# A change to a kernel

A Trainium2 kernel in raw Bass. Each change is traced through the code before it is run; then its result is given, and at the end why.

## The inputs

From the reference program:

~~~python
D_MODEL = 1024
BATCH = 1
SEQ = 1024
DEPTH = 2
N_MIXERS = 2
N_ATTN_LAYERS = (DEPTH + 1) // 2
N_MLSTM_LAYERS = DEPTH // 2
ATTN_HEADS = 16
ATTN_HEAD_DIM = D_MODEL // ATTN_HEADS
DILATION_PATTERNS = ((128, 1), (512, 4), (2048, 16))
N_GROUPS = len(DILATION_PATTERNS)
ATTN_GROUP_WIDTH = ATTN_HEADS * ATTN_HEAD_DIM
ATTN_IN_WIDTH = 3 * N_GROUPS * ATTN_GROUP_WIDTH
REL_BUCKETS = 32
REL_MAX_DISTANCE = 2048
MLSTM_HEADS = 4
MLSTM_V_DIM = D_MODEL // MLSTM_HEADS
MLSTM_QK_DIM = MLSTM_V_DIM // 2
MLSTM_CHUNK = 64
CONV_WIDTH = 4
MLSTM_QK_WIDTH = 2 * MLSTM_HEADS * MLSTM_QK_DIM
MLSTM_VW = MLSTM_HEADS * MLSTM_V_DIM
MLSTM_IN_WIDTH = MLSTM_QK_WIDTH + MLSTM_VW + D_MODEL + 2 * MLSTM_HEADS
D_FF = 4 * D_MODEL
EPS = 1e-6
kernel_name = "hybrid_dilated_attn_mlstm_trunk"
_drawn_inputs = setup_inputs
def setup_inputs(seed: int = 0) -> dict:
    key = jax.random.key(seed)
    ks = jax.random.split(key, 20)
    f32 = jnp.float32
    res_scale = (2.0 * DEPTH) ** -0.5
    nrm = lambda k, shape, sc: jax.random.normal(k, shape, f32) * sc
    f_bias = jnp.linspace(3.0, 6.0, MLSTM_HEADS, dtype=f32)
    gate_bias = jnp.concatenate([
        nrm(ks[9], (N_MLSTM_LAYERS, MLSTM_HEADS), 0.1),
        f_bias[None] + nrm(ks[10], (N_MLSTM_LAYERS, MLSTM_HEADS), 0.1)], axis=-1)
    return {
        "x": nrm(ks[0], (BATCH, SEQ, D_MODEL), 1.0),
        "mixer_norm": 1.0 + nrm(ks[1], (DEPTH, D_MODEL), 0.02),
        "mlp_norm": 1.0 + nrm(ks[2], (DEPTH, D_MODEL), 0.02),
        "rel_bias": nrm(ks[3], (REL_BUCKETS, N_GROUPS, ATTN_HEADS), 0.5),
        "attn_w_in": nrm(ks[4], (N_ATTN_LAYERS, D_MODEL, ATTN_IN_WIDTH), D_MODEL ** -0.5),
        "attn_q_gain": 1.0 + nrm(ks[5], (N_ATTN_LAYERS, N_GROUPS, ATTN_HEAD_DIM), 0.02),
        "attn_k_gain": 1.0 + nrm(ks[6], (N_ATTN_LAYERS, N_GROUPS, ATTN_HEAD_DIM), 0.02),
        "attn_w_out": nrm(ks[7], (N_ATTN_LAYERS, ATTN_GROUP_WIDTH, D_MODEL), ATTN_GROUP_WIDTH ** -0.5 * res_scale),
        "mlstm_w_in": nrm(ks[8], (N_MLSTM_LAYERS, D_MODEL, MLSTM_IN_WIDTH), D_MODEL ** -0.5),
        "mlstm_gate_bias": gate_bias,
        "mlstm_conv_w": nrm(ks[11], (N_MLSTM_LAYERS, CONV_WIDTH, MLSTM_QK_WIDTH), CONV_WIDTH ** -0.5),
        "mlstm_conv_b": nrm(ks[12], (N_MLSTM_LAYERS, MLSTM_QK_WIDTH), 0.02),
        "mlstm_out_gain": 1.0 + nrm(ks[13], (N_MLSTM_LAYERS, MLSTM_HEADS, MLSTM_V_DIM), 0.02),
        "mlstm_w_out": nrm(ks[14], (N_MLSTM_LAYERS, MLSTM_VW, D_MODEL), MLSTM_VW ** -0.5 * res_scale),
        "mlp_w_in": nrm(ks[15], (DEPTH, D_MODEL, D_FF), D_MODEL ** -0.5),
        "mlp_w_out": nrm(ks[16], (DEPTH, D_FF, D_MODEL), D_FF ** -0.5 * res_scale),
    }
def setup_inputs(seed=0):
    import zlib
    import numpy as np
    out = dict(_drawn_inputs(seed))
    spreads = {}
    factors = {'mixer_norm': 7.587,
     'mlp_norm': 3.364,
     'attn_q_gain': 8.0,
     'attn_k_gain': 8.0,
     'mlstm_conv_b': 200.0,
     'mlstm_out_gain': 186.36}
    for name, (base, spread) in spreads.items():
        noise = np.random.default_rng([zlib.crc32(name.encode()), seed]).standard_normal(out[name].shape)
        drawn = base * np.exp(spread * noise) if base else spread * noise
        out[name] = __import__('jax').numpy.asarray(drawn.astype(out[name].dtype))
    for name, factor in factors.items():
        out[name] = (out[name] * factor).astype(out[name].dtype)
    return out
~~~

## The kernel

This version passes the check below. Parts that the changes do not touch are left out, as marked.

~~~python
import math
from contextlib import ExitStack, contextmanager
import numpy as np
import concourse.bass as bass
from concourse import mybir
F32 = mybir.dt.float32
F32R = mybir.dt.float32r
ALU = mybir.AluOpType
ACT = mybir.ActivationFunctionType
AX = mybir.AxisListType
P = 128
DM = 1024
SEQ = 1024
KT = DM // P
TT = SEQ // P
HALF = 512
EPS = 1e-6
GROUPS = ((128, 1), (512, 4), (2048, 16))
NG = len(GROUPS)
HEADS = 16
HD = DM // HEADS
PAIRS = HEADS // 2
SECTIONS = PAIRS * NG
# ... lines 24 to 48 left out
def split_matmul(pe, out, a_hi, a_lo, b_hi, b_lo, first, last):
    pe.matmul(out, a_hi, b_hi, start=first, stop=False)
    pe.matmul(out, a_hi, b_lo, start=False, stop=False)
    return pe.matmul(out, a_lo, b_hi, start=False, stop=last)
def perm_view(ap, g, width):
    if g == 0:
        return ap
    return ap.rearrange("p (i r) -> p r i", r=GROUPS[g][1])
def perm_dest(buf, g, t0, width):
    if g == 0:
        return buf[:, t0:t0 + width]
    d = GROUPS[g][1]
    if g == 1:
        n, i0 = t0 // HALF, (t0 % HALF) // d
        return buf.rearrange("p (r n i) -> p r n i", r=d, n=2)[:, :, n, i0:i0 + width // d]
    return buf.rearrange("p (r i) -> p r i", r=d)[:, :, t0 // d:(t0 + width) // d]
# ... lines 65 to 79 left out
    def sem(name):
        made.append(nc.alloc_semaphore(name=prefix + name))
        return made[-1]
# ... lines 83 to 89 left out
        self.x_tiles, self.total, self.ring, self.wait_final = x_tiles, total, ring, wait_final
        self.squared, self.accumulated = sem("squared"), sem("accumulated")
    def square(self, act, n):
        for half in range(2):
# ... lines 94 to 100 left out
        for half in range(2):
# ... lines 102 to 111 left out
        self.x_tiles, self.rstd, self.ones, self.ring, self.banks = x_tiles, total, ones, ring, banks
        self.hT_hi, self.hT_lo, self.gain_dram = hT_hi, hT_lo, gain_dram
# ... lines 114 to 132 left out
    def wait_all(self, eng):
        eng.wait_ge(self.even_lo, KT)
        eng.wait_ge(self.odd_lo, KT)
# ... lines 136 to 172 left out
        sb = lambda n, s, d=F32: ctx.enter_context(nc.sbuf_tensor(n, s, d))
        sem = ctx.enter_context(phase_semaphores(nc, "const_"))
# ... lines 175 to 177 left out
        ps = ctx.enter_context(nc.psum_tensor("bias_ps", [HEADS, NG, HALF], F32))
# ... lines 179 to 220 left out
    for st in range(LAST_SUPER + 1):
        for j in range(TT):
            step(st, j)
# ... lines 224 to 235 stand in the diff
        sb = lambda n, s, d=F32: ctx.enter_context(nc.sbuf_tensor(n, s, d))
        ps = lambda n, s: ctx.enter_context(nc.psum_tensor(n, s, F32))
        sem = ctx.enter_context(phase_semaphores(nc, "at_"))
        W3 = 3 * P
        raw = sb("raw", [P, 4, W3])
        w_hi = sb("w_hi", [P, 2, KT, W3], F32R)
        w_lo = sb("w_lo", [P, 2, KT, W3], F32R)
        gains = sb("gains", [P, 2, NG])
        qk_hi = sb("qk_hi", [P, 2, 2, SEQ], F32R)
        qk_lo = sb("qk_lo", [P, 2, 2, SEQ], F32R)
        v_hi = sb("v_hi", [P, 3, P], F32R)
        v_lo = sb("v_lo", [P, 3, P], F32R)
        sq = sb("sq", [P, 2 * P])
        qkn = sb("qkn", [P, 2, 2 * P])
        ss = sb("ss", [P, 4])
        var = sb("var", [P, 4])
        rs = sb("rs", [P, 4])
        held = sb("held", [P, 1])
        minus_half = sb("minus_half", [P, 4])
        bias = [sb(f"bias{g}", [P, 2, 2 * P if g < 2 else P]) for g in range(NG)]
        pT_hi = sb("pT_hi", [P, 2, 2 * P], F32R)
        pT_lo = sb("pT_lo", [P, 2, 2 * P], F32R)
# ... lines 258 to 266 stand in the diff
        grown = sb("grown", [64, NG, 2, 16])
        part = sb("part", [64, NG, 2, 16])
# ... lines 269 to 291 stand in the diff
        compact_in = [sem(f"compact_in{g}") for g in range(2)]
        merge, diff_done, grown_done, share_done = sem("merge"), sem("diff_done"), sem("grown_done"), sem("share_done")
        share_out, wbc_in = sem("share_out"), [sem(f"wbc_in{i}") for i in range(2)]
        y_step, y_out = sem("y_step"), sem("y_out")
        set_done, half_set = sem("set_done"), sem("half_set")
        norm = NormInput(nc, ctx, "attn", sem, buffers.x_tiles, total, norm_gain, ones,
                         [ring[:], qkn[:].rearrange("p a c -> p (a c)"), bias[1][:].rearrange("p h k -> p (h k)")], [ps_p, ps_o], hT_hi, hT_lo)
        block = ctx.enter_context(nc.Block())
        def has_unit(st, j, back):
            return TT <= TT * st + j - back < TT * (SECTIONS + 1)
# ... lines 302 to 307 stand in the diff
        def _(sp):
            norm.load(sp)
            sp.dma_start(gains[0:HD, 0, :], q_gain).then_inc(gains_in, 16)
            sp.dma_start(gains[HD:P, 0, :], q_gain).then_inc(gains_in, 16)
            sp.dma_start(gains[0:HD, 1, :], k_gain).then_inc(gains_in, 16)
            sp.dma_start(gains[HD:P, 1, :], k_gain).then_inc(gains_in, 16)
            for n in range(TT + 4):
                if n >= 4:
                    sp.wait_ge(w_lo_done, n - 3)
                sp.dma_start(raw[:, n % 4], wqkv[n]).then_inc(raw_in[n % 4], 16)
# ... lines 318 to 323 stand in the diff
                if j == 2 and st < SECTIONS:
                    g, pair = st % NG, st // NG
                    if st >= NG:
                        sp.wait_ge(neg_done, TT * N - 2 * TT)
                    if st == 1:
                        norm.wait_all(sp)
# ... lines 330 to 364 left out
                if j == 0 and st >= 5 and (st - 5) % NG == 0:
                    pair = (st - 5) // NG
# ... lines 367 to 370 left out
                if j == 5 and st >= 5 and (st - 5) % NG == 0:
                    pair, par = (st - 5) // NG, ((st - 5) // NG) % 2
                    sp.wait_ge(y_step, 5 * pair + 5)
                    sp.dma_start(yT_dram[pair], o_raw[0][:, par, :]).then_inc(y_out, 16)
            run_supersteps(step)
            sp.wait_ge(y_out, 16 * PAIRS)
        @block.tensor
        def _(pe):
            def step(st, j):
                N = st
# ... lines 381 to 471 stand in the diff
        def _(act):
            def hi_part(n, slot, par, k):
                act.copy(w_hi[:, par, k, :], raw[:, slot, :]).then_inc(w_hi_done, 1)
            act.wait_ge(set_done, 2)
            norm.roots(act)
            for k in range(KT):
                act.wait_ge(raw_in[k % 4], 16 * (k // 4 + 1))
# ... lines 479 to 481 left out
            norm.wait_all(act)
            def step(st, j):
                N = st
# ... lines 485 to 537 stand in the diff
                        b0 = 0 if has_prev(sec % NG, u) else 1
# ... lines 539 to 563 stand in the diff
            dve.memset(bias[2][64:P, :, 64:P], MASKED).then_inc(set_done, 1)
            dve.wait_ge(gains_in, 64)
            dve.tensor_scalar(gains[:, 0, :], gains[:, 0, :], HD ** -0.5, None, ALU.mult).then_inc(set_done, 1)
            def step(st, j):
# ... lines 568 to 602 stand in the diff
                        b0 = 0 if has_prev(sec % NG, u) else 1
# ... lines 604 to 643 stand in the diff
                    base = 10 * pair
                    if j == 1:
                        dve.wait_ge(exp_done, TT * st - TT)
# ... lines 647 to 705 left out
        def _(pool):
            def lo_part(slot, par, k):
                pool.tensor_tensor(w_lo[:, par, k, :], raw[:, slot, :], w_hi[:, par, k, :].bitcast(F32),
                                   ALU.subtract).then_inc(w_lo_done, 1)
            pool.memset(minus_half[:], -0.5).then_inc(half_set, 1)
            for k in range(KT):
                pool.wait_ge(w_hi_done, k + 1)
                lo_part(k % 4, 0, k)
                if k % 4 == 3:
                    norm.odd_low(pool, k // 4)
            pool.wait_ge(half_set, 1)
# ... lines 717 to 725 stand in the diff
                        pool.wait_ge(qkn_done, T)
                    pool.tensor_tensor(rs[:], var[:], minus_half[:], ALU.pow).then_inc(rs_done, 1)
            run_supersteps(step)
class WeightStream:
    RAW = 2
    def __init__(self, nc, ctx, sem, name, pieces, done_at):
        self.pieces, self.done_at = pieces, done_at
        self.raw = ctx.enter_context(nc.sbuf_tensor(f"{name}_raw", [P, self.RAW, DM], F32))
        self.hi = ctx.enter_context(nc.sbuf_tensor(f"{name}_w_hi", [P, 2, DM], F32R))
        self.lo = ctx.enter_context(nc.sbuf_tensor(f"{name}_w_lo", [P, 2, DM], F32R))
        self.raw_in = [sem(f"raw_in{i}") for i in range(self.RAW)]
# ... lines 737 to 749 left out
    def low(self, pool, n):
        pool.wait_ge(self.hi_done, n + 1)
        pool.tensor_tensor(self.lo[:, n % 2, :], self.raw[:, n % self.RAW, :], self.hi[:, n % 2, :].bitcast(F32),
                           ALU.subtract).then_inc(self.lo_done, 1)
    def ready(self, pe, n):
        pe.wait_ge(self.lo_done, n + 1)
    def block(self, n, k):
        cols = slice(k * P, (k + 1) * P)
        return self.hi[:, n % 2, cols], self.lo[:, n % 2, cols]
    def row(self, n, kk):
# ... lines 760 to 765 stand in the diff
VW = DV + 1
OG_SLOTS = 6
def half_cols(half):
    return slice(half * HALF, (half + 1) * HALF)
class Mixer:
    def __init__(self, nc, ctx, qk, v1, gates, og_dram, gate_w, conv_w, conv_b):
# ... lines 772 to 778 stand in the diff
        self.g_lo = sb("g_lo", [P, KT, 2 * MH], F32R)
        self.cw = sb("cw", [P, QK_PIECES, CONV])
        self.cb = sb("cb", [P, QK_PIECES])
# ... lines 782 to 786 left out
    sb = lambda n, s, d=F32: ctx.enter_context(nc.sbuf_tensor(f"{name}_{n}", s, d))
    return (sb("hid_hi", [P, KT, SEQ], F32R), sb("hid_lo", [P, KT, SEQ], F32R), sb("positive", [P, 2, HALF]),
            sb("squared", [P, HALF]), sb("squares", [P, 2, HALF]))
# ... lines 790 to 792 left out
        sb = lambda n, s, d=F32: ctx.enter_context(nc.sbuf_tensor(f"{name}_{n}", s, d))
        sem = ctx.enter_context(phase_semaphores(nc, f"{name}_"))
# ... lines 795 to 846 left out
        hid_hi, hid_lo, positive, squared, squares = hid
# ... lines 848 to 851 left out
        ps = [ctx.enter_context(nc.psum_tensor(f"{name}_ps{i}", [P, HALF], F32)) for i in range(8)]
# ... lines 853 to 1217 left out
def mlstm_cell_phase(nc, ones, ident, gates, gate_bias, qk, v1, og_dram, yT):
    with ExitStack() as ctx:
        sb = lambda n, s, d=F32: ctx.enter_context(nc.sbuf_tensor(f"mc_{n}", s, d))
        psum = lambda n, s: ctx.enter_context(nc.psum_tensor(f"mc_{n}", s, F32))
        sem = ctx.enter_context(phase_semaphores(nc, "mc_"))
# ... lines 1223 to 1245 left out
        W = sb("W", [P, MH, P])
# ... lines 1247 to 1258 left out
        ps_s = psum("ps_s", [P, HALF])
# ... lines 1260 to 1269 left out
        E_done, scored, k_turned, W_done, W_turned = sem("E_done"), sem("scored"), sem("k_turned"), sem("W_done"), sem("W_turned")
        WT_done, kw_done, within, from_state, grown = sem("WT_done"), sem("kw_done"), sem("within"), sem("from_state"), sem("grown")
# ... lines 1272 to 1463 left out
            def outputs(c):
                dve.wait_ge(tail, 5 * c + 5)
                dve.wait_ge(og_in[c % 2], 16 * (c // 2 + 1))
                if c >= 1:
                    dve.wait_ge(y_turned, 2 * c)
                for h in range(MH):
                    dve.scalar_tensor_tensor(y[:, h * DV:(h + 1) * DV], num[:, c % 2, h, 0:DV], factor[:, h:h + 1],
                                             og[:, c % 2, h * DV:(h + 1) * DV], ALU.mult, ALU.mult).then_inc(y_done, 1)
# ... lines 1472 to 1503 left out
            def scores(c):
                cols = slice(c * P, (c + 1) * P)
                if c >= 1:
                    pe.wait_ge(W_done, c)
                for h in range(MH):
                    mm = pe.matmul(ps_s[:, h * P:(h + 1) * P], qk[:, h, cols], qk[:, MH + h, cols], start=True, stop=True)
                mm.then_inc(scored, 1)
                if c >= 1:
                    pe.wait_ge(kw_done, c)
                for h in range(MH):
                    mm = pe.transpose(ps_k[:, h * P:(h + 1) * P], qk[:, MH + h, cols], ident[:])
                mm.then_inc(k_turned, 1)
# ... lines 1516 to 1563 left out
def split_hidden(nc, name):
    with nc.sbuf_tensor(f"{name}_hT_hi", [P, KT, SEQ], F32R) as hi, nc.sbuf_tensor(f"{name}_hT_lo", [P, KT, SEQ], F32R) as lo:
        yield hi, lo
def trunk(nc, xT_in, mixer_gain, mlp_gain, rel_bias, onehot, wqkv, q_gain, k_gain, attn_wo, qk_pieces, vo_pieces,
          gate_w, gate_bias, conv_w, conv_b, out_gain, mlstm_wo, w1, w2, out):
    bias_dram = nc.dram_tensor("bias_dram", [NG, HEADS, BIAS_LEN], F32, kind="Internal").ap()
    yT_dram = nc.dram_tensor("yT_dram", [PAIRS, P, SEQ], F32, kind="Internal").ap()
    og_dram = nc.dram_tensor("og_dram", [TT, P, DM], F32, kind="Internal").ap()
# ... lines 1572 to 1577 stand in the diff
            hT_hi, hT_lo = first.enter_context(split_hidden(nc, "attn"))
            constants_phase(nc, ones, ident, rel_bias, onehot, bias_dram, xT_in, buffers.x_tiles, total)
            attention_phase(nc, ones, ident, buffers, total, mixer_gain[0], hT_hi, hT_lo, wqkv, q_gain, k_gain, bias_dram, yT_dram)
        xT = ctx.enter_context(nc.sbuf_tensor("xT", [P, KT, SEQ], F32, side="right"))
        with ExitStack() as cell:
            gates = cell.enter_context(nc.sbuf_tensor("mlstm_gates", [P, TT, 2 * MH], F32))
            with ExitStack() as dense:
                rstd = dense.enter_context(nc.sbuf_tensor("first_rstd", [P, SEQ], F32, side="right"))
                hT_lo = dense.enter_context(nc.sbuf_tensor("first_hT_lo", [P, KT, SEQ], F32R, side="right"))
                hT_hi = dense.enter_context(nc.sbuf_tensor("first_hT_hi", [P, KT, SEQ], F32R, side="right"))
                with ExitStack() as early:
                    hid = hidden_buffers(nc, early, "first")
                qk = cell.enter_context(nc.sbuf_tensor("mlstm_qk", [P, QK_PIECES, SEQ], F32))
# ... lines 1591 to 1597 left out
            mlstm_cell_phase(nc, ones, ident, gates, gate_bias, qk, v1, og_dram, yT)
        yT_scope.close()
# ... lines 1600 to 1605 stand in the diff
def stationary_pieces(w):
    return np.ascontiguousarray(w.reshape(KT, P, KT, P).transpose(2, 1, 0, 3)).reshape(KT, P, DM)
# ... lines 1608 to 1643 left out
~~~

## The check

Each version is built for the chip and then run in the instruction-level simulator with its race detector on. The run must end, and the outputs must be finite and agree with the reference within bounds. A version can fail by a data race, a semaphore race, a deadlock, NaN or inf, wrong values, a read of memory that it has not written, or a refusal by the build. The simulator fills memory that was never written with NaN and refuses most reads of bytes that still belong to an earlier tile. The race detector takes semaphore waits and drains, with what follows from them, as order. Queue order serves between TensorE's matmuls and transposes, except in the row-tile case below; on another engine it does not order a compute instruction's write after an earlier compute instruction's read, whatever the distance. It also counts as data races, when nothing orders them, two engines on one PSUM bank and 32-partition quadrant, reads included; two matmuls from different row tiles of one tiling mode into one bank and quadrant; and two Pool instructions in which different Q7 cores both read or both write the same 16 partitions, the cores being counted from each operand's start partition. A wait on an engine's compute instruction covers its earlier compute instructions. Most reads of SBUF or PSUM bytes last written under another tensor's name are refused, padding included.

## Change 1, to the kernel above

~~~diff
--- before.py
+++ after.py
@@ -224,12 +224,12 @@
 class AttentionBuffers:
     def __init__(self, nc, ctx):
         sb = lambda n, s: ctx.enter_context(nc.sbuf_tensor(n, s, F32))
-        self.vT = sb("vT", [P, 2, SEQ])
+        self.v_raw = sb("v_raw", [P, 2, SEQ])
         self.o_g0 = sb("o_g0", [P, 2, SEQ])
         self.o_g2 = sb("o_g2", [P, 1, SEQ])
         self.w_bc = sb("w_bc", [P, 2, SEQ])
         self.prob = sb("prob", [P, 2, 2, 2 * P])
-        self.x_tiles = [b[:, i, :] for b in (self.vT, self.o_g0, self.w_bc) for i in range(2)]
+        self.x_tiles = [b[:, i, :] for b in (self.v_raw, self.o_g0, self.w_bc) for i in range(2)]
         self.x_tiles += [self.o_g2[:, 0, :], self.prob[:].rearrange("p a h k -> p (a h k)")]
 def attention_phase(nc, ones, ident, buffers, total, norm_gain, hT_hi, hT_lo, wqkv, q_gain, k_gain, bias_dram, yT_dram):
     with ExitStack() as ctx:
@@ -258,9 +258,11 @@
         stat = sb("stat", [P, 2, 4 * TT])
         neg_max = sb("neg_max", [P, 2, 2 * TT])
         stat_rows = sb("stat_rows", [4 * TT, P])
-        vT, w_bc, prob = buffers.vT, buffers.w_bc, buffers.prob
+        w_bc, prob = buffers.w_bc, buffers.prob
+        v_raw = buffers.v_raw[:].rearrange("p s (u c) -> p s u c", c=P)
         o_raw = [buffers.o_g0, total[:].rearrange("p (o t) -> p o t", o=1), buffers.o_g2]
         ring = sb("ring", [P, HALF])
+        v_out = ring[:, 0:2 * P].rearrange("p (s c) -> p s c", c=P)
         compact = sb("compact", [64, NG, 2, 2, 16])
         top = sb("top", [64, 2, 16])
         diff = sb("diff", [64, NG, 2, 16])
@@ -269,23 +271,24 @@
         den = sb("den", [64, 2, 16])
         share = sb("share", [64, NG, 2, 16])
         ps_qk = [ps(f"ps_qk{i}", [P, HALF]) for i in range(2)]
-        ps_v = ps("ps_v", [P, HALF])
         ps_t = ps("ps_t", [P, HALF])
         ps_s = [ps(f"ps_s{h}", [P, HALF]) for h in range(2)]
         ps_p = ps("ps_p", [P, HALF])
         ps_o = ps("ps_o", [P, HALF])
         stat_dram = nc.dram_tensor("stat_dram", [NG, 2, 2, SEQ], F32, kind="Internal").ap()
+        v_dram = nc.dram_tensor("v_dram", [2, SEQ, P], F32, kind="Internal").ap()
         share_dram = nc.dram_tensor("share_dram", [NG, 2, SEQ], F32, kind="Internal").ap()
         raw_in = [sem(f"raw_in{i}") for i in range(4)]
         gains_in = sem("gains_in")
         bias_in = [sem(f"bias_in{g}") for g in range(NG)]
         w_hi_done, w_lo_done = sem("w_hi_done"), sem("w_lo_done")
-        qk_mm, v_mm, turned = sem("qk_mm"), sem("v_mm"), sem("turned")
+        qk_mm, turned = sem("qk_mm"), sem("turned")
         scored, p_turned, pv_done = sem("scored"), sem("p_turned"), sem("pv_done")
         squared, reduced, rs_done, qkn_done = sem("squared"), sem("reduced"), sem("rs_done"), sem("qkn_done")
         var_done = sem("var_done")
         turn_hi, turn_lo = sem("turn_hi"), sem("turn_lo")
-        vT_done = sem("vT_done")
+        v_kept, v_stored, v_in = sem("v_kept"), [sem(f"v_stored{i}") for i in range(2)], [sem(f"v_in{i}") for i in range(2)]
+        v_hi_done, v_lo_done = sem("v_hi_done"), sem("v_lo_done")
         maxed, neg_done, exp_done = sem("maxed"), sem("neg_done"), sem("exp_done")
         p_hi_done, p_lo_done, o_done = sem("p_hi_done"), sem("p_lo_done"), sem("o_done")
         rows_done, rows_out = sem("rows_done"), sem("rows_out")
@@ -302,6 +305,23 @@
         def unit(st, j, back):
             sec, u = divmod(TT * (st - 1) + j - back, TT)
             return sec, u
+        def v_loads(sec):
+            return 64 * (sec // NG) + (16, 32, 64)[sec % NG]
+        def unit_order(sec, half):
+            rows = v_dram[sec % 2, half * HALF:(half + 1) * HALF]
+            if sec % NG == 0:
+                return [(v_raw[:, sec % 2, 4 * half:4 * half + 4, :], rows.rearrange("(u p) c -> p u c", p=P))]
+            if sec % NG == 1:
+                dest = v_raw[:, sec % 2].rearrange("p (r n) c -> p r n c", n=2)[:, :, half, :]
+                return [(dest, rows.rearrange("(i r) c -> i r c", r=4))]
+            src = rows.rearrange("(i u b) c -> b i u c", b=2, u=TT)
+            return [(v_raw[64 * b + 32 * half:64 * b + 32 * half + 32, sec % 2], src[b]) for b in range(2)]
+        def halves_needed(sec, u):
+            if sec % NG == 0:
+                return {0: [0], 4: [1]}.get(u, [])
+            if sec % NG == 1:
+                return {0: [0], 1: [1]}.get(u, [])
+            return [0, 1] if u == 0 else []
         def has_prev(g, u):
             return u > 0 if g == 0 else (u % 2 == 1 if g == 1 else False)
         @block.sync
@@ -318,6 +338,22 @@
             def step(st, j):
                 N = st
                 T = TT * N + j
+                if 1 <= T <= TT * SECTIONS:
+                    sec, t = divmod(T - 1, TT)
+                    if sec >= 2 and t == 0:
+                        for half in range(2):
+                            sp.wait_ge(v_in[half], v_loads(sec - 2))
+                    sp.wait_ge(v_kept, T)
+                    sp.dma_start(v_dram[sec % 2, t * P:(t + 1) * P, :], v_out[:, t % 2, :]).then_inc(v_stored[t % 2], 16)
+                    if t % 4 == 3:
+                        if sec == 0:
+                            norm.wait_all(sp)
+                        if sec >= 2:
+                            sp.wait_ge(v_lo_done, TT * (sec - 1))
+                        for slot in range(2):
+                            sp.wait_ge(v_stored[slot], 16 * (T // 2))
+                        for dest, src in unit_order(sec, t // 4):
+                            sp.dma_start(dest, src).then_inc(v_in[t // 4], 16)
                 if TT * st + j + 12 < TT * SECTIONS:
                     sp.wait_ge(w_lo_done, T + 9)
                     sp.dma_start(raw[:, j % 4], wqkv[T + 12]).then_inc(raw_in[j % 4], 16)
@@ -381,91 +417,98 @@
                 T = TT * N + j
                 U = T - TT
                 par = st % 2
-                if st < SECTIONS:
-                    if st >= 1 or j >= 2:
+                def products(ks):
+                    if st >= SECTIONS:
+                        return
+                    if T >= 2 and ks[0] == 0:
                         pe.wait_ge(qkn_done, T - 1)
-                    for k in range(KT):
+                        pe.wait_ge(v_kept, T - 1)
+                    for k in ks:
                         if st == 0 and j % 4 == 0:
                             norm.wait_tile(pe, j // 4, k)
                         if j == 0:
                             pe.wait_ge(w_hi_done, TT * N + k + 1)
                             pe.wait_ge(w_lo_done, TT * N + k + 1)
-                        mm = split_matmul(pe, ps_qk[j % 2][:, 0:2 * P],
+                        mm = split_matmul(pe, ps_qk[j % 2][:, 0:W3],
                                           hT_hi[:, k, j * P:(j + 1) * P], hT_lo[:, k, j * P:(j + 1) * P],
-                                          w_hi[:, par, k, 0:2 * P], w_lo[:, par, k, 0:2 * P], k == 0, k == KT - 1)
-                    mm.then_inc(qk_mm, 1)
-                if (st >= 1 or j >= 1) and st <= SECTIONS:
-                    if TT * st + j >= 2:
+                                          w_hi[:, par, k, :], w_lo[:, par, k, :], k == 0, k == KT - 1)
+                    if ks[-1] == KT - 1:
+                        mm.then_inc(qk_mm, 1)
+                def turn_tiles():
+                    rows = j == 1 and st >= 2 and (st - 2) % NG < 2
+                    tile = 1 <= T <= TT * SECTIONS
+                    if not (rows or tile):
+                        return
+                    if T >= 2:
                         pe.wait_ge(turn_hi, T - 1)
                         pe.wait_ge(turn_lo, T - 1)
-                    if TT * st + j - 1 < TT * SECTIONS:
+                    if tile:
                         pe.wait_ge(qkn_done, T)
                         for a in range(2):
                             mm = pe.transpose(ps_t[:, a * P:(a + 1) * P], qkn[:, (j - 1) % 2, a * P:(a + 1) * P], ident[:])
-                    if st >= 1:
-                        if j == 0:
-                            pe.wait_ge(vT_done, 2 * N)
-                        mm = pe.transpose(ps_t[:, 2 * P:3 * P], vT[:, (st - 1) % 2, j * P:(j + 1) * P], ident[:])
-                    if j == 1 and st >= 2 and (st - 2) % NG < 2:
+                    if rows:
                         pe.wait_ge(exp_done, U - 1)
                         pe.wait_ge(neg_done, U - 1)
                         mm = pe.transpose(ps_t[0:4 * TT, 3 * P:4 * P], stat[:, (st - 2) % 2, :], ident[:])
                     mm.then_inc(turned, 1)
-                if has_unit(st, j, 1):
-                    sec, u = unit(st, j, 1)
-                    g = sec % NG
-                    pe.wait_ge(exp_done, U)
+                def weigh_values():
                     if has_unit(st, j, 2):
+                        sec, u = unit(st, j, 2)
+                        g = sec % NG
+                        whole = TT * sec + u
                         pe.wait_ge(p_hi_done, U - 1)
                         pe.wait_ge(p_lo_done, U - 1)
-                    for h in range(2):
-                        for b in range(0 if has_prev(g, u) else 1, 2):
-                            c = (2 * b + h) * P
-                            mm = pe.transpose(ps_p[:, c:c + P], prob[:, u % 2, h, b * P:(b + 1) * P], ident[:])
-                    mm.then_inc(p_turned, 1)
-                if st < SECTIONS:
-                    half = j // 4
-                    if j == 0 and st >= 1:
-                        pe.wait_ge(vT_done, 2 * N)
-                    if j == 4:
-                        pe.wait_ge(vT_done, 2 * N + 1)
-                    for k in range(2 * (j % 4), 2 * (j % 4) + 2):
-                        mm = split_matmul(pe, ps_v[:], w_hi[:, par, k, 2 * P:3 * P], w_lo[:, par, k, 2 * P:3 * P],
-                                          hT_hi[:, k, half * HALF:(half + 1) * HALF],
-                                          hT_lo[:, k, half * HALF:(half + 1) * HALF], k == 0, k == KT - 1)
-                    if j % 4 == 3:
-                        mm.then_inc(v_mm, 1)
-                if has_unit(st, j, 0):
-                    sec, u = unit(st, j, 0)
-                    g, sp_ = sec % NG, sec % 2
-                    if j == 0:
-                        pe.wait_ge(turn_hi, T)
-                        pe.wait_ge(turn_lo, T)
+                        pe.wait_ge(v_hi_done, U - 1)
+                        pe.wait_ge(v_lo_done, U - 1)
+                        if has_unit(st, j, 3):
+                            pe.wait_ge(o_done, U - 2)
+                        first = 0 if has_prev(g, u) else 1
+                        for b in range(first, 2):
+                            slot = (whole - 1 + b) % 3
+                            mm = split_matmul(pe, ps_o[:, 0:2 * P], v_hi[:, slot, :], v_lo[:, slot, :],
+                                              pT_hi[:, b, :], pT_lo[:, b, :], b == first, b == 1)
+                        mm.then_inc(pv_done, 1)
+                def turn_probabilities():
                     if has_unit(st, j, 1):
+                        sec, u = unit(st, j, 1)
+                        g = sec % NG
                         pe.wait_ge(exp_done, U)
-                    k0 = (u - 1) * P if has_prev(g, u) else u * P
-                    c0 = 0 if has_prev(g, u) else P
-                    for h in range(2):
-                        rows = slice(HD * h, HD * h + HD)
-                        mm = split_matmul(pe, ps_s[h][:, c0:2 * P],
-                                          qk_hi[rows, sp_, 0, u * P:(u + 1) * P], qk_lo[rows, sp_, 0, u * P:(u + 1) * P],
-                                          qk_hi[rows, sp_, 1, k0:(u + 1) * P], qk_lo[rows, sp_, 1, k0:(u + 1) * P],
-                                          True, True)
-                    mm.then_inc(scored, 1)
-                if has_unit(st, j, 1):
-                    sec, u = unit(st, j, 1)
-                    g = sec % NG
-                    whole = TT * sec + u
-                    pe.wait_ge(p_hi_done, U)
-                    pe.wait_ge(p_lo_done, U)
-                    if has_unit(st, j, 2):
-                        pe.wait_ge(o_done, U - 1)
-                    first = 0 if has_prev(g, u) else 1
-                    for b in range(first, 2):
-                        slot = (whole - 1 + b) % 3
-                        mm = split_matmul(pe, ps_o[:, 0:2 * P], v_hi[:, slot, :], v_lo[:, slot, :],
-                                          pT_hi[:, b, :], pT_lo[:, b, :], b == first, b == 1)
-                    mm.then_inc(pv_done, 1)
+                        if has_unit(st, j, 2):
+                            pe.wait_ge(p_hi_done, U - 1)
+                            pe.wait_ge(p_lo_done, U - 1)
+                        for h in range(2):
+                            for b in range(0 if has_prev(g, u) else 1, 2):
+                                c = (2 * b + h) * P
+                                mm = pe.transpose(ps_p[:, c:c + P], prob[:, u % 2, h, b * P:(b + 1) * P], ident[:])
+                        mm.then_inc(p_turned, 1)
+                def scores():
+                    if has_unit(st, j, 0):
+                        sec, u = unit(st, j, 0)
+                        g, sp_ = sec % NG, sec % 2
+                        if j == 0:
+                            pe.wait_ge(turn_hi, T)
+                            pe.wait_ge(turn_lo, T)
+                        if has_unit(st, j, 1):
+                            pe.wait_ge(exp_done, U)
+                        k0 = (u - 1) * P if has_prev(g, u) else u * P
+                        c0 = 0 if has_prev(g, u) else P
+                        for h in range(2):
+                            rows = slice(HD * h, HD * h + HD)
+                            mm = split_matmul(pe, ps_s[h][:, c0:2 * P],
+                                              qk_hi[rows, sp_, 0, u * P:(u + 1) * P], qk_lo[rows, sp_, 0, u * P:(u + 1) * P],
+                                              qk_hi[rows, sp_, 1, k0:(u + 1) * P], qk_lo[rows, sp_, 1, k0:(u + 1) * P],
+                                              True, True)
+                        mm.then_inc(scored, 1)
+                if st == 0:
+                    products(range(KT))
+                    turn_tiles()
+                else:
+                    products(range(KT // 2))
+                    turn_tiles()
+                    weigh_values()
+                    products(range(KT // 2, KT))
+                    turn_probabilities()
+                    scores()
             norm.sums(pe)
             run_supersteps(step)
         @block.scalar
@@ -485,53 +528,64 @@
                 T = TT * N + j
                 U = T - TT
                 par = st % 2
-                if j == 0 and 1 <= st <= SECTIONS:
-                    act.wait_ge(v_mm, 2 * N)
-                    g, vp = (st - 1) % NG, (st - 1) % 2
-                    act.copy(perm_dest(vT[:, vp, :], g, HALF, HALF), perm_view(ps_v[:], g, HALF)).then_inc(vT_done, 1)
-                if j == 4 and st < SECTIONS:
-                    act.wait_ge(v_mm, 2 * N + 1)
-                    g = st % NG
-                    act.copy(perm_dest(vT[:, par, :], g, 0, HALF), perm_view(ps_v[:], g, HALF)).then_inc(vT_done, 1)
-                if has_unit(st, j, 1):
-                    sec, u = unit(st, j, 1)
-                    g, sp_ = sec % NG, sec % 2
-                    act.wait_ge(neg_done, U)
-                    if has_unit(st, j, 3):
-                        act.wait_ge(p_turned, U - 2)
-                    c0 = 0 if has_prev(g, u) else P
-                    for h in range(2):
-                        a = act.activation(prob[:, u % 2, h, c0:2 * P], ps_s[h][:, c0:2 * P], ACT.Exp,
-                                           bias=neg_max[:, sp_, h * TT + u:h * TT + u + 1],
-                                           accum_out=stat[:, sp_, (2 + h) * TT + u:(2 + h) * TT + u + 1])
-                    a.then_inc(exp_done, 1)
-                if has_unit(st, j, 2):
-                    sec, u = unit(st, j, 2)
-                    g = sec % NG
-                    act.wait_ge(pv_done, U - 1)
-                    if u == 0:
-                        pair_st = sec // NG
-                        if g == 0 and pair_st >= 2:
-                            act.wait_ge(y_out, 16 * (pair_st) - 16)
-                        if g >= 1 and pair_st >= 1:
-                            act.wait_ge(y_step, 5 * (pair_st) - 5 + 2 * g)
-                    ob = o_raw[g][:, (sec // NG) % 2 if g == 0 else 0, :]
-                    act.copy(ob[0:HD, u * P:(u + 1) * P], ps_o[0:HD, 0:P])
-                    act.copy(ob[HD:P, u * P:(u + 1) * P], ps_o[HD:P, P:2 * P]).then_inc(o_done, 1)
-                if j == 3 and st >= 4 and (st - 4) % NG == 0:
-                    act.wait_ge(diff_done, (st - 4) // NG + 1)
-                    act.activation(grown[:], diff[:], ACT.Exp).then_inc(grown_done, 1)
-                if st + 1 < SECTIONS:
-                    if j == 0 and st >= 1:
-                        act.wait_ge(qk_mm, TT * N)
-                        act.wait_ge(v_mm, 2 * N)
-                    act.wait_ge(raw_in[j % 4], 32 * N + 16 * (3 + j // 4))
-                    hi_part(T, j % 4, (st + 1) % 2, j)
-                if st < SECTIONS:
-                    act.wait_ge(qk_mm, T + 1)
-                    if TT * st + j >= 1:
-                        act.wait_ge(reduced, T)
-                    act.activation(sq[:], ps_qk[j % 2][:, 0:2 * P], ACT.Square).then_inc(squared, 1)
+                def exponentials():
+                    if has_unit(st, j, 1):
+                        sec, u = unit(st, j, 1)
+                        g, sp_ = sec % NG, sec % 2
+                        act.wait_ge(neg_done, U)
+                        if has_unit(st, j, 3):
+                            act.wait_ge(p_turned, U - 2)
+                        c0 = 0 if has_prev(g, u) else P
+                        for h in range(2):
+                            a = act.activation(prob[:, u % 2, h, c0:2 * P], ps_s[h][:, c0:2 * P], ACT.Exp,
+                                               bias=neg_max[:, sp_, h * TT + u:h * TT + u + 1],
+                                               accum_out=stat[:, sp_, (2 + h) * TT + u:(2 + h) * TT + u + 1])
+                        a.then_inc(exp_done, 1)
+                def turned_tiles():
+                    if 1 <= T <= TT * SECTIONS:
+                        act.wait_ge(turned, T)
+                        sec, t = divmod(T - 1, TT)
+                        g = sec % NG
+                        for a in range(2):
+                            ins = act.activation(perm_dest(qk_hi[:, sec % 2, a, :], g, t * P, P),
+                                                 perm_view(ps_t[:, a * P:(a + 1) * P], g, P), ACT.Copy,
+                                                 scale=gains[:, a, g:g + 1])
+                        ins.then_inc(turn_hi, 1)
+                def outputs():
+                    if has_unit(st, j, 2):
+                        sec, u = unit(st, j, 2)
+                        g = sec % NG
+                        act.wait_ge(pv_done, U - 1)
+                        if u == 0:
+                            pair = sec // NG
+                            if g == 0 and pair >= 2:
+                                act.wait_ge(y_out, 16 * pair - 16)
+                            if g >= 1 and pair >= 1:
+                                act.wait_ge(y_step, 5 * pair - 5 + 2 * g)
+                        ob = o_raw[g][:, (sec // NG) % 2 if g == 0 else 0, :]
+                        act.copy(ob[0:HD, u * P:(u + 1) * P], ps_o[0:HD, 0:P])
+                        act.copy(ob[HD:P, u * P:(u + 1) * P], ps_o[HD:P, P:2 * P]).then_inc(o_done, 1)
+                def unit_values():
+                    if has_unit(st, j, 1):
+                        sec, u = unit(st, j, 1)
+                        for half in halves_needed(sec, u):
+                            act.wait_ge(v_in[half], v_loads(sec))
+                        act.copy(v_hi[:, (U - 1) % 3, :], v_raw[:, sec % 2, u, :]).then_inc(v_hi_done, 1)
+                def weights():
+                    if st + 1 < SECTIONS:
+                        if j == 0 and st >= 1:
+                            act.wait_ge(qk_mm, TT * N)
+                        act.wait_ge(raw_in[j % 4], 32 * N + 16 * (3 + j // 4))
+                        hi_part(T, j % 4, (st + 1) % 2, j)
+                def squares_and_values():
+                    if st < SECTIONS:
+                        act.wait_ge(qk_mm, T + 1)
+                        if T >= 1:
+                            act.wait_ge(reduced, T)
+                        act.activation(sq[:], ps_qk[j % 2][:, 0:2 * P], ACT.Square).then_inc(squared, 1)
+                        if T >= 2:
+                            act.wait_ge(v_stored[j % 2], 16 * (T // 2))
+                        act.copy(v_out[:, j % 2, :], ps_qk[j % 2][:, 2 * P:W3]).then_inc(v_kept, 1)
                 def turned_probabilities():
                     if has_unit(st, j, 1):
                         sec, u = unit(st, j, 1)
@@ -539,25 +593,21 @@
                         act.wait_ge(p_turned, U)
                         act.copy(pT_hi[:, b0:2, :],
                                  ps_p[:].rearrange("p (b c) -> p b c", b=2)[:, b0:2, :]).then_inc(p_hi_done, 1)
-                def turned_tiles():
-                    if (st >= 1 or j >= 1) and st <= SECTIONS:
-                        act.wait_ge(turned, T)
-                        if TT * st + j - 1 < TT * SECTIONS:
-                            sec, t = divmod(TT * st + j - 1, TT)
-                            g = sec % NG
-                            for a in range(2):
-                                ins = act.activation(perm_dest(qk_hi[:, sec % 2, a, :], g, t * P, P),
-                                                     perm_view(ps_t[:, a * P:(a + 1) * P], g, P), ACT.Copy,
-                                                     scale=gains[:, a, g:g + 1])
-                        if st >= 1:
-                            ins = act.copy(v_hi[:, (TT * (st - 1) + j) % 3, :], ps_t[:, 2 * P:3 * P])
-                        ins.then_inc(turn_hi, 1)
-                if j == 0:
+                if st == 0:
+                    weights()
+                    squares_and_values()
                     turned_tiles()
-                    turned_probabilities()
-                else:
-                    turned_probabilities()
-                    turned_tiles()
+                    return
+                exponentials()
+                turned_tiles()
+                outputs()
+                unit_values()
+                if j == 3 and st >= 4 and (st - 4) % NG == 0:
+                    act.wait_ge(diff_done, (st - 4) // NG + 1)
+                    act.activation(grown[:], diff[:], ACT.Exp).then_inc(grown_done, 1)
+                weights()
+                squares_and_values()
+                turned_probabilities()
             run_supersteps(step)
         @block.vector
         def _(dve):
@@ -568,35 +618,55 @@
                 N = st
                 T = TT * N + j
                 U = T - TT
-                if has_unit(st, j, 1):
-                    sec, u = unit(st, j, 1)
-                    g, sp_ = sec % NG, sec % 2
-                    n = 2 * P if has_prev(g, u) else P
-                    if u == 0:
-                        per = 16 if g < 2 else 32
-                        dve.wait_ge(bias_in[g], per * (sec // NG) + per)
-                    dve.wait_ge(scored, U)
-                    dve.memset(held[:], 0.0)
-                    for h in range(2):
-                        width = 2 * P if g < 2 else P
-                        rev = bass.AP(bias[g][:].tensor, h * width + n - 1, [[2 * width, P], [-1, n]])
-                        s = ps_s[h][:, 2 * P - n:2 * P]
-                        dve.tensor_tensor_reduce(s, s, rev, 1.0, -3.0e38, ALU.add, ALU.max,
-                                                 stat[:, sp_, h * TT + u:h * TT + u + 1]).then_inc(maxed, 1)
-                    dve.wait_ge(maxed, 2 * U)
-                    dve.tensor_scalar(neg_max[:, sp_, u:2 * TT:TT], stat[:, sp_, u:2 * TT:TT], -1.0, None,
-                                      ALU.mult).then_inc(neg_done, 1)
-                merge_step(st, j)
-                if st < SECTIONS:
-                    dve.wait_ge(squared, T + 1)
-                    if TT * st + j >= 1:
-                        dve.wait_ge(var_done, T)
-                    dve.tensor_reduce(ss[:], sq[:].rearrange("p (h e) -> p h e", e=HD), AX.X, ALU.add)\
-                        .then_inc(reduced, 1)
-                    dve.wait_ge(reduced, T + 1)
-                    if TT * st + j >= 1:
-                        dve.wait_ge(rs_done, T)
-                    dve.tensor_scalar(var[:], ss[:], 1.0 / HD, EPS, ALU.mult, ALU.add).then_inc(var_done, 1)
+                def maxima():
+                    if has_unit(st, j, 1):
+                        sec, u = unit(st, j, 1)
+                        g, sp_ = sec % NG, sec % 2
+                        n = 2 * P if has_prev(g, u) else P
+                        if u == 0:
+                            per = 16 if g < 2 else 32
+                            dve.wait_ge(bias_in[g], per * (sec // NG) + per)
+                        dve.wait_ge(scored, U)
+                        dve.memset(held[:], 0.0)
+                        for h in range(2):
+                            width = 2 * P if g < 2 else P
+                            rev = bass.AP(bias[g][:].tensor, h * width + n - 1, [[2 * width, P], [-1, n]])
+                            s = ps_s[h][:, 2 * P - n:2 * P]
+                            dve.tensor_tensor_reduce(s, s, rev, 1.0, -3.0e38, ALU.add, ALU.max,
+                                                     stat[:, sp_, h * TT + u:h * TT + u + 1]).then_inc(maxed, 1)
+                        dve.wait_ge(maxed, 2 * U)
+                        dve.tensor_scalar(neg_max[:, sp_, u:2 * TT:TT], stat[:, sp_, u:2 * TT:TT], -1.0, None,
+                                          ALU.mult).then_inc(neg_done, 1)
+                def turned_tiles():
+                    if j == 1 and st >= 2 and (st - 2) % NG < 2:
+                        if T <= TT * SECTIONS:
+                            dve.wait_ge(turn_hi, T)
+                        else:
+                            dve.wait_ge(turned, T)
+                        if st >= 3:
+                            dve.wait_ge(rows_out, 16 * (2 * ((st - 2) // NG) + (st - 2) % NG))
+                        dve.tensor_copy(stat_rows[:], ps_t[0:4 * TT, 3 * P:4 * P]).then_inc(rows_done, 1)
+                    if 1 <= T <= TT * SECTIONS:
+                        dve.wait_ge(turn_hi, T)
+                        sec, t = divmod(T - 1, TT)
+                        g = sec % NG
+                        for a in range(2):
+                            ins = dve.scalar_tensor_tensor(
+                                perm_dest(qk_lo[:, sec % 2, a, :], g, t * P, P),
+                                perm_view(ps_t[:, a * P:(a + 1) * P], g, P), gains[:, a, g:g + 1],
+                                perm_dest(qk_hi[:, sec % 2, a, :].bitcast(F32), g, t * P, P), ALU.mult, ALU.subtract)
+                        ins.then_inc(turn_lo, 1)
+                def variances():
+                    if st < SECTIONS:
+                        dve.wait_ge(squared, T + 1)
+                        if T >= 1:
+                            dve.wait_ge(var_done, T)
+                        dve.tensor_reduce(ss[:], sq[:].rearrange("p (h e) -> p h e", e=HD), AX.X, ALU.add)\
+                            .then_inc(reduced, 1)
+                        dve.wait_ge(reduced, T + 1)
+                        if T >= 1:
+                            dve.wait_ge(rs_done, T)
+                        dve.tensor_scalar(var[:], ss[:], 1.0 / HD, EPS, ALU.mult, ALU.add).then_inc(var_done, 1)
                 def turned_probabilities():
                     if has_unit(st, j, 1):
                         sec, u = unit(st, j, 1)
@@ -604,40 +674,27 @@
                         dve.wait_ge(p_hi_done, U)
                         dve.tensor_tensor(pT_lo[:, b0:2, :], ps_p[:].rearrange("p (b c) -> p b c", b=2)[:, b0:2, :],
                                           pT_hi[:, b0:2, :].bitcast(F32), ALU.subtract).then_inc(p_lo_done, 1)
-                def turned_tiles():
-                    if (st >= 1 or j >= 1) and st <= SECTIONS:
-                        dve.wait_ge(turn_hi, T)
-                        if j == 1 and st >= 2 and (st - 2) % NG < 2:
-                            if st >= 3:
-                                dve.wait_ge(rows_out, 16 * (2 * ((st - 2) // NG) + (st - 2) % NG))
-                            dve.tensor_copy(stat_rows[:], ps_t[0:4 * TT, 3 * P:4 * P]).then_inc(rows_done, 1)
-                        if TT * st + j - 1 < TT * SECTIONS:
-                            sec, t = divmod(TT * st + j - 1, TT)
-                            g = sec % NG
-                            for a in range(2):
-                                ins = dve.scalar_tensor_tensor(
-                                    perm_dest(qk_lo[:, sec % 2, a, :], g, t * P, P),
-                                    perm_view(ps_t[:, a * P:(a + 1) * P], g, P), gains[:, a, g:g + 1],
-                                    perm_dest(qk_hi[:, sec % 2, a, :].bitcast(F32), g, t * P, P), ALU.mult, ALU.subtract)
-                        if st >= 1:
-                            slot = (TT * (st - 1) + j) % 3
-                            ins = dve.tensor_tensor(v_lo[:, slot, :], ps_t[:, 2 * P:3 * P], v_hi[:, slot, :].bitcast(F32),
-                                                    ALU.subtract)
-                        ins.then_inc(turn_lo, 1)
-                if j == 0:
+                def normalise():
+                    if st < SECTIONS:
+                        dve.wait_ge(rs_done, T + 1)
+                        dve.wait_ge(v_kept, T + 1)
+                        if T >= 2:
+                            dve.wait_ge(turned, T - 1)
+                        dve.tensor_tensor(qkn[:, j % 2, :].rearrange("p (h e) -> p h e", e=HD),
+                                          ps_qk[j % 2][:, 0:2 * P].rearrange("p (h e) -> p h e", e=HD),
+                                          rs[:].rearrange("p (h o) -> p h o", o=1).to_broadcast([P, 4, HD]), ALU.mult)\
+                            .then_inc(qkn_done, 1)
+                if st == 0:
+                    variances()
                     turned_tiles()
-                    turned_probabilities()
-                else:
-                    turned_probabilities()
-                    turned_tiles()
-                if st < SECTIONS:
-                    dve.wait_ge(rs_done, T + 1)
-                    if TT * st + j >= 2:
-                        dve.wait_ge(turned, T - 1)
-                    dve.tensor_tensor(qkn[:, j % 2, :].rearrange("p (h e) -> p h e", e=HD),
-                                      ps_qk[j % 2][:, 0:2 * P].rearrange("p (h e) -> p h e", e=HD),
-                                      rs[:].rearrange("p (h o) -> p h o", o=1).to_broadcast([P, 4, HD]), ALU.mult)\
-                        .then_inc(qkn_done, 1)
+                    normalise()
+                    return
+                maxima()
+                turned_tiles()
+                merge_step(st, j)
+                variances()
+                turned_probabilities()
+                normalise()
             def merge_step(st, j):
                 if st >= 4 and (st - 4) % NG == 0:
                     pair = (st - 4) // NG
@@ -717,9 +774,16 @@
             def step(st, j):
                 N = st
                 T = TT * N + j
+                U = T - TT
                 if st + 1 < SECTIONS:
                     pool.wait_ge(w_hi_done, T + TT + 1)
                     lo_part(j % 4, (st + 1) % 2, j)
+                if has_unit(st, j, 1):
+                    sec, u = unit(st, j, 1)
+                    slot = (U - 1) % 3
+                    pool.wait_ge(v_hi_done, U)
+                    pool.tensor_tensor(v_lo[:, slot, :], v_raw[:, sec % 2, u, :], v_hi[:, slot, :].bitcast(F32),
+                                       ALU.subtract).then_inc(v_lo_done, 1)
                 if st < SECTIONS:
                     pool.wait_ge(var_done, T + 1)
                     if TT * st + j >= 1:
@@ -760,6 +824,8 @@
         cols = slice(kk * HALF, (kk + 1) * HALF)
         return self.hi[:, n % 2, cols], self.lo[:, n % 2, cols]
 CONV = 4
+LINE_PAD = 24
+PAD_COLS = SEQ + 56
 QK_PIECES = 2 * MH
 VO_CHUNKS = 4
 VO_PIECES = 4 * VO_CHUNKS
@@ -772,7 +838,7 @@
         sb = lambda n, s, d=F32: ctx.enter_context(nc.sbuf_tensor(f"mi_{n}", s, d))
         self.qk, self.v1, self.gates, self.og_dram = qk, v1, gates, og_dram
         self.gate_w, self.conv_w, self.conv_b = gate_w, conv_w, conv_b
-        self.padded = sb("padded", [P, 2, CONV - 1 + SEQ])
+        self.padded = sb("padded", [P, 2, PAD_COLS])
         self.sig = sb("sig", [P, 2, HALF])
         self.g_raw = sb("g_raw", [P, KT, 2 * MH])
         self.g_hi = sb("g_hi", [P, KT, 2 * MH], F32R)
@@ -1572,6 +1638,7 @@
     with ExitStack() as ctx:
         ones = ctx.enter_context(nc.sbuf_tensor("ones", [P, P], F32))
         ident = ctx.enter_context(nc.sbuf_tensor("ident", [P, P], F32))
+        ctx.enter_context(nc.sbuf_tensor("line_pad", [P, LINE_PAD], F32, side="right"))
         total = ctx.enter_context(nc.sbuf_tensor("total", [P, SEQ], F32, side="right"))
         with ExitStack() as first:
             buffers = AttentionBuffers(nc, first)
@@ -1600,6 +1667,7 @@
         hT_lo = ctx.enter_context(nc.sbuf_tensor("second_hT_lo", [P, KT, SEQ], F32R, side="right"))
         hT_hi = ctx.enter_context(nc.sbuf_tensor("second_hT_hi", [P, KT, SEQ], F32R, side="right"))
         rstd = ctx.enter_context(nc.sbuf_tensor("second_rstd", [P, SEQ], F32, side="right"))
+        ctx.enter_context(nc.sbuf_tensor("second_lead", [P, 64], F32))
         hid = hidden_buffers(nc, ctx, "second")
         dense_block(nc, "second", xT, total, rstd, ones, ident, hT_hi, hT_lo, hid, mlstm_wo, yT, None, out_gain, None,
                     w1[1], w2[1], mlp_gain[1], None, [], None, out)
~~~

### Trace

1. Hunks, in order.
 - `AttentionBuffers`: `vT` renamed `v_raw`, same shape, still in `x_tiles`.
 - Attention buffers: `v_raw` is viewed as [P,2,8,128]; `v_out` is the first 256 columns of `ring`.
 - PSUM and semaphores: `ps_v` goes, leaving 7 banks; `v_dram` is new; `v_mm` and `vT_done` go; `v_kept`, `v_stored`, `v_in`, `v_hi_done`, `v_lo_done` come.
 - Helpers `v_loads`, `unit_order`, `halves_needed`.
 - SP: stores V tiles and reloads them in unit order.
 - PE: products are 384 wide; `turn_tiles`, `weigh_values`, `turn_probabilities` and `scores` become functions in a new order.
 - ACT, DVE: same regrouping; the guard of the turned tiles changes. Pool: makes `v_lo`.
 - Mixer: `padded` grows from 1027 to 1080 columns; `line_pad` (96 B) and `second_lead` (256 B) are added.

2. Is the wider product legal? `ps_qk[j % 2][:, 0:W3]` is 384 fp32 = 1536 B, inside one 2 KiB bank, and the moving width 384 is below 512. The output is [token, channel], the layout that `v_hi` needs as `lhsT`. Reuse at T waits on `qkn_done` and `v_kept` at T-1, which cover both readers of tile T-2. ACT and DVE do not meet in the bank either: DVE reads it in `normalise` only after `v_kept` T+1.

3. Does `v_out` overlap a live `ring`? ACT runs `norm.wait_all(act)` before its supersteps, so the norm's low parts are complete. The norm's own use of `ring` is in left-out lines. Each slot is rewritten only after its store: at T=2 ACT waits `v_stored[0]` >= 16 (tile 0), at T=3 `v_stored[1]` >= 16, at T=4 `v_stored[0]` >= 32 (tiles 0 and 2). Counts match.

4. DRAM round trip. At T=4, t=3, SP waits 16*(4//2)=32 on each slot: two stores each, so all four tiles have landed before the load. The section 0 load into `v_raw` also follows `norm.wait_all(sp)`, which protects the x tiles. Section 2 reuses slot 0: at T=17 SP waits `v_in[0]` and `v_in[1]` >= 16, so the old reads of `v_dram[0]` are over; at T=20 it waits `v_lo_done` >= 8, so the units of section 0 are consumed, and Pool's own wait on `v_hi_done` brings ACT's reads with it.

5. Can different increments meet a wait on `v_in`? Section 0 half 0 is issued at T=4 and awaited by ACT at T=9. Section 1 half 0 is issued at T=12 after `v_kept` >= 12, which ACT gives at step 11, after that wait. Half 1: awaited at T=13, next issue at T=16. Section 2 adds 32 per half through two DMAs, and `v_loads(2)` = 64 asks for both. Its waits come at T=25; section 3 issues at T=28. No ambiguity.

6. Is the unit order right? Group 1: `perm_dest` puts (r, n) at columns (2r+n)*128, and the load sends residue r of half n to unit 2r+n. Group 2: unit u holds residues 2u+b with partition 64b+i; `"(i u b) c -> b i u c"` with 32 i per half, at partitions 64b+32*half, agrees. `halves_needed` names both halves at u=0 for group 2, and half 1 at u=1 for group 1.

7. `v_hi` slots. At step T ACT writes unit U-1 into slot (U-1)%3. The old unit U-4 was last read with unit U-3; `outputs` earlier in the same step waited `pv_done` >= U-1, which covers unit U-2. Pool's `v_lo` write follows `v_hi_done` U, which ACT issues after that wait. Both operands of the Pool instruction are SBUF, which is legal. PE waits `v_hi_done` and `v_lo_done` at U-1 before reading.

8. Order in a steady step, T=17, U=9. PE: half of the products, tiles turned on `qkn_done` 17 (DVE step 16), values of unit 7 on `p_hi_done` 8 (ACT step 16), the rest of the products, probabilities of unit 8 on `exp_done` 9 (ACT step 17, from `neg_done` 9, from `scored` 9, PE step 16), then scores. ACT's `squares_and_values` waits `qk_mm` 18, which PE gives before it needs anything later than `exp_done` 9. No cycle here. Step 0 starts with T=0 products and `turn_tiles` returning at once.

9. The guard of `turn_tiles`. The removed text was `if (st >= 1 or j >= 1) and st <= SECTIONS`, which bounded the stat-row transpose too. Now `rows = j == 1 and st >= 2 and (st - 2) % NG < 2` has no upper bound on `st`. What is the last `st`? PAIRS=8, SECTIONS=24. `run_supersteps` visits `range(LAST_SUPER + 1)`; the constant is in left-out lines, but SP ends with `sp.wait_ge(y_out, 16 * PAIRS)` and its printed increments occur at `j == 5`, (st-5)%3==0: st = 5, 8, ..., 26. Eight increments are needed, so st=26 must be visited.

10. Run the tail. st=24, j=1: T=193, (22)%3=1, `rows` true, `tile` false. PE waits `turn_hi` and `turn_lo` >= 192; both reach 192 at T=192. It passes, `turned` becomes 193, and DVE takes the `else` and waits `turned` >= 193. Fine.
 st=25, j=1: 23%3=2, nothing.
 st=26, j=1: T=209, 24%3=0, `rows` true, `tile` false. PE reaches `pe.wait_ge(turn_hi, T - 1)`, that is 208.

11. Could `turn_hi` reach 208? Its only increment is ACT's, under `if 1 <= T <= TT * SECTIONS`, once per T: 192 in all. `turn_lo` has the same bound and total. PE therefore never passes. DVE at the same step has T > 192 and waits `turned` >= 209, while `turned` has 192 tile increments plus one at T=193: 193. DVE also stops, in `turned_tiles()`, ahead of `merge_step(26, 1)`. Neither wait depends on scheduling.

12. Remaining places. The total SBUF space cannot be formed from the printed lines; the growths are 96 B, 256 B and 424 B. The use of `padded` is left out. Neither is reached before the attention phase ends in the run.

13. Weighing. The V path through DRAM, its semaphores and the slots close. The certain fault is the lost upper bound on `rows`: at st=26, j=1, PE needs 208 from a semaphore that stops at 192, and DVE needs 209 from one that stops at 193. The forecast is that the attention phase hangs in its last superstep.

Verdict before the run: it deadlocks (chance of passing: 4 in 100).

### Result

The version deadlocked.

~~~text
DeadlockException: Deadlock detected!
simulate(): machine quiescent with 5 timeline(s) still parked — deadlock:
  Core 0: PE is stuck at I-12223 (EventSemaphore, just before kernel.py:452): at_turn_hi (Sem120) is 192 and must be >= 208. Everything found on this core that adds to it has run; ACT I-16113 (Activation, kernel.py:550) is the last in program order.
  Core 0: DVE is stuck at I-20668 (EventSemaphore, just before kernel.py:648): at_turned (Sem111) is 193 and must be >= 209. PE I-12225 (Matmult, kernel.py:452) would add 1, but comes 2 instructions after I-12223, where PE is stuck. What has yet to be added would bring it only to 194.
  Core 0: ACT is stuck at I-22047 (EventSemaphore, just after kernel.py:607): barrier_Pool_Activation_PE_DVE_SP_release (Sem97) is 0 and must be >= 1. PL I-22056 (EventSemaphore, just before kernel.py:84) would add 4, but comes 1 instruction after I-22055, where PL is stuck; 7 more instructions would add to it.
  Core 0: PL is stuck at I-22055 (EventSemaphore, just before kernel.py:84): barrier_Pool_Activation_PE_DVE_SP_gather (Sem96) is 1 and must be >= 4. ACT I-22059 (Drain, just before kernel.py:813) would add 1, but comes 1 instruction after I-22047, where ACT is stuck; 30 more instructions would add to it.
  Core 0: SP is stuck at I-1495 (DMACopy, kernel.py:410): at_y_step (Sem146) is 36 and must be >= 40. DVE I-20671 (TensorTensor, kernel.py:747) would add 1, but comes 2 instructions after I-20668, where DVE is stuck; 3 more instructions would add to it.
~~~

## Trying a fix

Steps 9 to 11 found this fault: `rows` has no upper bound. PE's at_turn_hi 192 against 208 and DVE's at_turned 193 against 209 are the waits at st=26, j=1. SP's at_y_step 36 follows from DVE; ACT and PL merely stand at the barrier.

~~~diff
--- before.py
+++ after.py
@@ -436,5 +436,5 @@
                         mm.then_inc(qk_mm, 1)
                 def turn_tiles():
-                    rows = j == 1 and st >= 2 and (st - 2) % NG < 2
+                    rows = j == 1 and 2 <= st <= SECTIONS and (st - 2) % NG < 2
                     tile = 1 <= T <= TT * SECTIONS
                     if not (rows or tile):
@@ -639,5 +639,5 @@
                                           ALU.mult).then_inc(neg_done, 1)
                 def turned_tiles():
-                    if j == 1 and st >= 2 and (st - 2) % NG < 2:
+                    if j == 1 and 2 <= st <= SECTIONS and (st - 2) % NG < 2:
                         if T <= TT * SECTIONS:
                             dve.wait_ge(turn_hi, T)
~~~

Both engines skip the stat rows at st=26, where no section is left, and keep them at st=24, whose `turned` 193 meets its wait. DVE then reaches `merge_step(26, 1)` and can supply `y_step` 40. No count or space grows. The remaining risk is a fault in the later phases, which the hang kept from running: the wider `padded`, `line_pad` and `second_lead` rest partly on left-out lines. That risk is modest. Chance of passing: 85 in 100.

The patched version passed the check.

The pass confirms that PE and DVE get through the tail and that the later phases, which the hang had kept from finishing, hold in the check; the patched version was not run on a chip. The patch cures the fault: it drops only stat-row work for a section that does not exist and gives up neither overlap nor any part of the change. The two hunks were tested together, so neither is proven alone. By the code, the PE hunk alone would leave DVE waiting.

## Why change 1 failed

A wait above a semaphore's final total never passes; the rule follows from the code's counts. Before the change, the `j == 1` test stood inside `(st >= 1 or j >= 1) and st <= SECTIONS` on both PE and DVE, which kept it from sections past the last. A chip would hang too: the Trainium skill's "Debugging Trainium Hangs" names an unsatisfiable semaphore wait as a usual cause.

The trace in hindsight. The forecast of the trace was right, and by the real cause. Steps 9 to 11 decided it: they saw the missing bound, ran the tail and compared each wait with its semaphore's final total.

Step 12 is false where it sets the space sum aside with "Neither is reached before the attention phase ends": a space refusal comes at the build, before any run. The result settles that doubt, since the build accepted the kernel.

Step 13's "last superstep" rests on `LAST_SUPER`, which is left out; step 9 showed only that st=26 is visited. Steps 3 and 12 left the norm's use of `ring` and the use of `padded` unseen. The patched version's pass finds no fault in them in the simulator.

To carry over. When guarded blocks are regrouped into functions, check that every inner condition still has each outer bound that it relied on, and run the tail trips comparing each wait with the final total of its semaphore.
